# A change to a kernel

A Trainium2 kernel in Tile for eight cores. Each change is traced through the code before it is run; then its result is given, and at the end why.

## The inputs

From the reference program:

~~~python
D_MODEL = 2048
BATCH = 1
SEQ = 256
DEPTH = 2
CHUNK = 64
N_MIXERS = 2
N_HEADS = 16
HEAD_DIM = D_MODEL // N_HEADS
Q_BLOCK = 128
SGU_CHUNK = 128
SGU_WIDTH = D_MODEL
SGU_GROUPS = 16
SGU_GROUP_DIM = SGU_WIDTH // SGU_GROUPS
D_FF = 4 * D_MODEL
N_FOX = (DEPTH + 1) // 2
N_SGU = DEPTH // 2
EPS = 1e-6
NEG_INF = -1e30
kernel_name = "fox_gmlp_interleaved_hybrid"
_drawn_inputs = setup_float32
def setup_float32(seed: int = 0) -> dict:
    key = jax.random.key(0)
    ks = jax.random.split(key, 20)
    f32 = jnp.float32
    d_in = D_MODEL ** -0.5
    x = jax.random.normal(ks[0], (BATCH, SEQ, D_MODEL), f32)
    g_mix = 1.0 + 0.05 * jax.random.normal(ks[1], (DEPTH, D_MODEL), f32)
    g_mlp = 1.0 + 0.05 * jax.random.normal(ks[2], (DEPTH, D_MODEL), f32)
    fox_w_in = d_in * jax.random.normal(ks[3], (N_FOX, D_MODEL, 3 * D_MODEL + N_HEADS), f32)
    fox_b_f = jnp.linspace(2.0, 6.0, N_HEADS, dtype=f32)[None, :] + 0.1 * jax.random.normal(ks[4], (N_FOX, N_HEADS), f32)
    fox_g_q = 1.0 + 0.05 * jax.random.normal(ks[5], (N_FOX, HEAD_DIM), f32)
    fox_g_k = 1.0 + 0.05 * jax.random.normal(ks[6], (N_FOX, HEAD_DIM), f32)
    fox_w_out = d_in * jax.random.normal(ks[7], (N_FOX, D_MODEL, D_MODEL), f32)
    sgu_w_in = d_in * jax.random.normal(ks[8], (N_SGU, D_MODEL, 2 * SGU_WIDTH), f32)
    sgu_b_in = 0.02 * jax.random.normal(ks[9], (N_SGU, 2 * SGU_WIDTH), f32)
    sgu_g_v = 1.0 + 0.05 * jax.random.normal(ks[10], (N_SGU, SGU_GROUPS, SGU_GROUP_DIM), f32)
    sgu_w_s = 0.5 * SGU_CHUNK ** -0.5 * jax.random.normal(ks[11], (N_SGU, SGU_GROUPS, SGU_CHUNK, SGU_CHUNK), f32)
    sgu_b_s = 1.0 + 0.1 * jax.random.normal(ks[12], (N_SGU, SGU_GROUPS, SGU_CHUNK), f32)
    sgu_w_out = SGU_WIDTH ** -0.5 * jax.random.normal(ks[13], (N_SGU, SGU_WIDTH, D_MODEL), f32)
    mlp_w1 = d_in * jax.random.normal(ks[14], (DEPTH, D_MODEL, D_FF), f32)
    mlp_w2 = 0.5 * D_FF ** -0.5 * jax.random.normal(ks[15], (DEPTH, D_FF, D_MODEL), f32)
    return {"x": x, "g_mix": g_mix, "g_mlp": g_mlp,
            "fox_w_in": fox_w_in, "fox_b_f": fox_b_f, "fox_g_q": fox_g_q, "fox_g_k": fox_g_k, "fox_w_out": fox_w_out,
            "sgu_w_in": sgu_w_in, "sgu_b_in": sgu_b_in, "sgu_g_v": sgu_g_v, "sgu_w_s": sgu_w_s, "sgu_b_s": sgu_b_s, "sgu_w_out": sgu_w_out,
            "mlp_w1": mlp_w1, "mlp_w2": mlp_w2}
def setup_float32(seed=0):
    import zlib
    import numpy as np
    out = dict(_drawn_inputs(seed))
    spreads = {}
    factors = {'fox_g_q': 3.941, 'fox_g_k': 4.481, 'sgu_b_in': 5.017, 'sgu_g_v': 6.966}
    for name, (base, spread) in spreads.items():
        noise = np.random.default_rng([zlib.crc32(name.encode()), seed]).standard_normal(out[name].shape)
        drawn = base * np.exp(spread * noise) if base else spread * noise
        out[name] = __import__('jax').numpy.asarray(drawn.astype(out[name].dtype))
    for name, factor in factors.items():
        out[name] = (out[name] * factor).astype(out[name].dtype)
    return out
def setup_inputs():
    return {k: jnp.asarray(v).astype(jnp.bfloat16) for k, v in setup_float32(0).items()}
~~~

## The kernel

This version passes the check below.

~~~python
import concourse.bass as bass
from concourse import mybir
from concourse.masks import make_identity
BF = mybir.dt.bfloat16
F32 = mybir.dt.float32
AF = mybir.ActivationFunctionType
OP = mybir.AluOpType
AX = mybir.AxisListType
RG = [list(range(8))]
ALL = ("core_a", "core_b", "hbm")
P = 128
D = 2048
KT = 16
EPS = 1e-6
NEG = -1e30
DEPTH_DMA = 4
def input_shard_spec():
    return {
        "g_mlp": (None, ALL),
        "fox_b_f": (None, ALL),
        "fox_w_out": (None, None, ALL),
        "sgu_g_v": (None, ALL, None),
        "sgu_w_s": (None, ALL, None, None),
        "sgu_b_s": (None, ALL, None),
        "sgu_w_out": (None, None, ALL),
        "mlp_w1": (None, None, ALL),
    }
def kernel(tc, ins, outs):
    nc = tc.nc
    with (
        tc.sbuf_pool(name="cst", bufs=1) as cst,
        tc.sbuf_pool(name="wts", bufs=3) as wts,
        tc.sbuf_pool(name="wk", bufs=2) as wk,
        tc.psum_pool(name="acc", bufs=3) as accp,
        tc.psum_pool(name="wm", bufs=1) as wmp,
        tc.psum_pool(name="sm", bufs=4) as smp,
    ):
        def cb(shape, dt, name):
            return cst.tile(shape, dt, name=name)
        ORDER = ["o", "xg1", "a2a0", "xg2", "g", "xg3", "fin"]
        PIECES = [(0, 96), (96, 112), (208, 48)]
        NQ = len(PIECES)
        rbuf = [[cb([P, 8, 256], BF, f"r{i}_{c}") for i in range(3)] for c in range(2)]
        recv = {("fw", 0): cb([P, 8, 2 * KT], BF, "fw")[:]}
        for i, n in enumerate(ORDER):
            for c in range(2):
                t = rbuf[c][2 if n == "fin" else i % 3]
                recv[n, c] = t[:]
                if c == 1 and n == "fin":
                    del recv[n, c]
                    for q, (o, w) in enumerate(PIECES):
                        recv[f"fin{q}", c] = t[:].rearrange("p a b -> p (a b)")[:, 8 * o:8 * (o + w)].rearrange("p (s f) -> p s f", s=8)
                if n.startswith("xg"):
                    del recv[n, c]
                    th = t[:].rearrange("p a b -> p (a b)").rearrange("p (j s f) -> p j s f", j=2, s=8)
                    for j in range(2):
                        recv[f"{n}h{j}", c] = th[:, j]
                    recv["s" + n, c] = cb([P, 8, 2], BF, f"r_s{n}{c}")[:]
        axb = [cb([P, 8, 256], BF, f"ax{i}") for i in range(4)]
        for c in range(2):
            for t in range(4):
                tl = rbuf[c][1 - t][:] if t < 2 else axb[2 * c + t - 2][:]
                recv[f"ax{t}", c] = tl
        dmas = []
        DEP = mybir.DependencyInfo(mybir.DependencyClass.Sync, mybir.DependencyReason.DATA)
        def chain(i, small=False, depth=DEPTH_DMA):
            if len(dmas) >= depth:
                tc.add_manual_dep(i.ins, dmas[-depth].ins.name, DEP, reason="dma depth")
            if not small:
                dmas.append(i)
        x0 = ins["x"][0]
        rows0 = cb([KT, P], BF, "rows0")
        nc.scalar.dma_start(out=rows0[:], in_=ins["g_mix"][0].rearrange("(k p) -> k p", p=P))
        gqk_r = cb([1, 2, P], BF, "gqk_r")
        bf_b = cb([P, 2], BF, "bf_b")
        fwm = cb([P, 2, KT], BF, "fwm")
        xt = []
        for c in range(2):
            xt.append(wk.tile([P, D], BF, name=f"x{c}", tag="b4", bufs=4))
        def load_x(c):
            for h in range(2):
                chain(nc.sync.dma_start(out=xt[c][:, h * 1024:(h + 1) * 1024], in_=x0[c * P:(c + 1) * P, h * 1024:(h + 1) * 1024]))
        load_x(0)
        load_x(1)
        pid = nc.sync.partition_id()
        def group():
            t = wts.tile([P, 4, 4096], BF, name="w", tag="w")
            return t
        pending = []
        PUMP = {
            ("o", 0): 3, ("xg1", 0): 13, ("xg1", 1): 17, ("a2a0", 0): 3, ("xg2", 0): 1, ("sxg2", 0): 13, ("g", 0): 8, ("xg3", 0): 3,
            ("a2a0", 1): 7, ("xg2", 1): 2, ("sxg2", 1): 13, ("g", 1): 4, ("xg3", 1): 1000,
        }
        def release(key, gate):
            pump(PUMP.get(key, 0), gate)
        def pump(n, gate=None):
            for _ in range(min(n, len(pending))):
                i = pending.pop(0)()
                if gate is not None:
                    tc.add_manual_dep(i.ins, gate.ins.name, DEP, reason="dma gate")
                gate = None
        def load_w(t, i, src, nsplit=4, extra=()):
            k, n = src.shape[1], src.shape[2]
            tv = t[:, i, :].rearrange("p (k n) -> p k n", k=k)
            st = k // nsplit
            def piece(j):
                d = nc.sync.dma_start(out=tv[:, j * st:(j + 1) * st, :], in_=src[:, j * st:(j + 1) * st, :])
                chain(d, depth=nsplit - 1 if nsplit > 4 else 4)
                if j < len(extra):
                    chain(nc.sync.dma_start(out=extra[j][0], in_=extra[j][1]), True)
                return d
            for j in range(nsplit):
                pending.append(lambda j=j: piece(j))
            return tv
        wqv = ins["fox_w_in"][0].rearrange("(k p) n -> p k n", p=P)
        g0 = group()
        NR = 8
        rows = cb([NR, P], BF, "rows")
        xs = cb([P, 2, 256], BF, "xs")
        extra = [
            [
                (fwm[:], ins["fox_w_in"][0, bass.ds(pid * 256, 256), 6144:6160].rearrange("(k p) n -> p k n", p=P)),
                (gqk_r[:, 0, :], ins["fox_g_q"][0].unsqueeze(0)),
                (gqk_r[:, 1, :], ins["fox_g_k"][0].unsqueeze(0)),
                (bf_b[:], ins["fox_b_f"][0].partition_broadcast(P)),
            ],
            [
                (rows[0:2, :], ins["g_mlp"][0].rearrange("(k p) -> k p", p=P)),
                (rows[2:4, :], ins["g_mix"][1, bass.ds(pid * 256, 256)].rearrange("(k p) -> k p", p=P)),
                (rows[4:6, :], ins["g_mlp"][1].rearrange("(k p) -> k p", p=P)),
            ],
            [(rows[6:8, :], ins["sgu_b_s"][0])],
        ]
        w_qkv = [load_w(g0, i, wqv[:, :, bass.ds(pid * 256 + 2048 * i, 256)], extra=extra[i], nsplit=4) for i in range(3)]
        pump(12)
        ident = cb([P, P], BF, "ident")
        make_identity(nc, ident[:])
        ones1 = cb([P, 1], BF, "ones1")
        nc.vector.memset(ones1[:], 1.0)
        tl = cb([P, 1], F32, "tl")
        nc.scalar.activation(tl[:], ones1[:], AF.Ln)
        euler = cb([P, 4], F32, "euler")
        nc.vector.memset(euler[:], 2.718281828459045)
        mhalf = cb([P, 4], F32, "mhalf")
        nc.vector.memset(mhalf[:], -0.5)
        ones = cb([P, P], BF, "ones")
        nc.vector.memset(ones[:], 1.0)
        ucum = cb([P, P], BF, "ucum")
        nc.gpsimd.affine_select(out=ucum[:], in_=ones[:], pattern=[[1, P]], compare_op=OP.is_ge, fill=0.0, base=0, channel_multiplier=-1)
        zer = cb([P, P], BF, "zer")
        nc.vector.memset(zer[:], 0.0)
        pidg = nc.gpsimd.partition_id()
        pidv = nc.vector.partition_id()
        mask = cb([P, P], BF, "mask")
        nc.gpsimd.affine_select(out=mask[:], in_=zer[:], pattern=[[-1, P]], compare_op=OP.is_ge, fill=NEG, base=0, channel_multiplier=1)
        rD = float(D) ** 0.5
        rH = float(P) ** 0.5
        wg_ps = wmp.tile([P, 3, P], F32, name="warm")
        warm_ps, gqk_ps = wg_ps[:, 0, :], wg_ps[:, 1:3, :]
        gt0 = cb([P, KT], F32, "gt0")
        gt = cb([P, NR], F32, "gt")
        gqk = cb([P, 2, P], F32, "gqk")
        def warm(n):
            for _ in range(n):
                nc.tensor.matmul(warm_ps, lhsT=ones[:], rhs=ones[:], start=True, stop=True)
        def setup_g0():
            t = smp.tile([P, KT], BF, name="sm_g0", tag="sm")
            nc.tensor.transpose(t[:], rows0[:], ident[0:KT, 0:KT])
            nc.vector.tensor_scalar(gt0[:], t[:], rD, None, OP.mult)
        def setup_gqk():
            nc.tensor.matmul(gqk_ps, lhsT=ones[0:1, :], rhs=gqk_r[:], start=True, stop=True)
            return gqk_ps
        def setup_gqk2(t):
            nc.vector.tensor_scalar(gqk[:, 0, :], t[:, 0, :], rH * float(P) ** -0.5, None, OP.mult)
            nc.vector.tensor_scalar(gqk[:, 1, :], t[:, 1, :], rH, None, OP.mult)
        def setup_gt():
            t = smp.tile([P, NR], BF, name="sm_gt", tag="sm")
            nc.tensor.transpose(t[:], rows[:], ident[0:NR, 0:NR])
            nc.vector.tensor_scalar(gt[:, 0:6], t[:, 0:6], rD, None, OP.mult)
            nc.vector.tensor_copy(gt[:, 6:8], t[:, 6:8])
        w_fo = load_w(g0, 3, ins["fox_w_out"][0].rearrange("(k p) n -> p k n", p=P), nsplit=4)
        gv_b = cb([P, 2, P], BF, "gv_b")
        bin_b = cb([P, 2, 256], BF, "bin_b")
        ws = cb([P, 2, P], BF, "ws")
        sgu_consts = [
            (gv_b[:], ins["sgu_g_v"][0].partition_broadcast(P)),
            (bin_b[:], ins["sgu_b_in"][0].rearrange("(s n) -> s n", s=2)[:, bass.ds(pid * 256, 256)].partition_broadcast(P)),
            (ws[:], ins["sgu_w_s"][0].rearrange("g t s -> t g s")),
        ]
        def load_mlp(l):
            v1 = ins["mlp_w1"][l].rearrange("(k p) n -> p k n", p=P)
            ga = group()
            a = [load_w(ga, t, v1[:, :, t * 256:(t + 1) * 256], nsplit=4 + 4 * l) for t in range(4)]
            gb = group()
            if l == 0:
                v2 = ins["mlp_w2"][0, bass.ds(pid * 1024, 1024)].rearrange("(k p) n -> p k n", p=P)
                return a, [load_w(gb, t, v2[:, :, t * 512:(t + 1) * 512]) for t in range(4)], gb
            v2 = ins["mlp_w2"][1].rearrange("(s t j p) n -> p s t j n", s=8, t=4, j=2)[:, :, :, :, bass.ds(pid * 256, 256)]
            for t in range(4):
                for c in range(8):
                    def piece(t=t, c=c):
                        d = nc.sync.dma_start(out=gb[:, t, c * 512:(c + 1) * 512].rearrange("p (j n) -> p j n", j=2), in_=v2[:, c, t])
                        chain(d, depth=7)
                        return d
                    pending.append(piece)
            return a, gb[:].rearrange("p t (s j n) -> p t s j n", s=8, j=2)
        gvb = cb([P, 2, P], F32, "gvb")
        wsT = cb([P, 2, P], BF, "wsT")
        def setup_sgu():
            nc.vector.tensor_scalar(gvb[:], gv_b[:], rH, None, OP.mult)
            wsT_ps = smp.tile([P, 2, P], BF, name="sm_ws", tag="sm")
            for g in range(2):
                nc.tensor.transpose(wsT_ps[:, g, :], ws[:, g, :], ident[:])
            nc.vector.tensor_copy(wsT[:], wsT_ps[:])
            for g in range(2):
                nc.gpsimd.affine_select(out=wsT[:, g, :], in_=wsT[:, g, :], pattern=[[1, P]], compare_op=OP.is_ge, fill=0.0, base=0, channel_multiplier=-1)
        w_mlp = [load_mlp(0), None]
        siv = ins["sgu_w_in"][0].rearrange("(k p) n -> p k n", p=P)
        gs = group()
        w_si = [None, None]
        for i, sl in enumerate((1, 0)):
            w_si[sl] = load_w(gs, i, siv[:, :, bass.ds(pid * 256 + 2048 * sl, 256)], extra=sgu_consts if i == 0 else ())
        w_so = load_w(gs, 2, ins["sgu_w_out"][0].rearrange("(k p) n -> p k n", p=P))
        w_mlp[1] = load_mlp(1)
        pump(6)
        all_recv = [t[:] for r in rbuf + [axb] for t in r] + [t for k, t in recv.items() if k[0][0] == "s" or k[0] == "fw"]
        kT = cb([P, 2, 256], BF, "kT")
        v_all = cb([P, 2, 256], BF, "v_all")
        sp_all = cb([P, 2, 2, 2], BF, "sp_all")
        res = [None, None]
        with tc.collective(replica_groups=RG, shared_outs=all_recv, sems=len(recv)) as cc:
            sem = {k: cc.sems[i] for i, k in enumerate(recv)}
            def exchange(key, src):
                dst = recv[key]
                if key[0].startswith("a2a"):
                    n = cc.remote_dma_broadcast_einops(dst, src, remote_sem=sem[key], rearrange="R p S f -> S p R f")
                else:
                    n = cc.remote_dma_broadcast_einops(dst, src, remote_sem=sem[key], repeat="R p f -> S p R f")
                cc.wait_inc(sem[key], n, acquire=[dst])
                return dst
            def copy_xs(c):
                nc.gpsimd.tensor_copy(xs[:, c, :], xt[c][:, bass.ds(pidg * 256, 256)])
            def gain_res(c, x, gcol):
                rg = wk.tile([P, 2, P], F32, name=f"rg{c}", bufs=1)
                for j in range(2):
                    nc.scalar.activation(rg[:, j, :], x[:, j, :], AF.Copy, scale=gt[:, gcol + j:gcol + j + 1])
                R["rg", c] = rg
            def stage_res(c):
                t = smp.tile([P, 2, P], BF, name="sm_xr", tag="sm")
                for j in range(2):
                    nc.tensor.transpose(t[:, j, :], xs[:, c, j * P:(j + 1) * P], ident[:])
                xr = wk.tile([P, 2, P], BF, name=f"xr{c}", bufs=1)
                nc.scalar.copy(xr[:], t[:])
                R["xn", c] = xr
                gain_res(c, t, 0)
            def mean_sq(ss, name):
                e = wk.tile([P, 1], F32, name="e" + name)
                nc.vector.tensor_scalar(e[:], ss, D * EPS, None, OP.add)
                return e
            def rsqrt(x, name, n=1):
                r = wk.tile([P, n], F32, name=name)
                nc.gpsimd.tensor_tensor(r[:], x, mhalf[:, 0:n], OP.pow)
                return r
            bulk = []
            busy = []
            R = {}
            def add(g):
                bulk.append(g)
                return g
            def fill(us, w=0.0):
                if busy:
                    return
                busy.append(1)
                while us > 0 and bulk:
                    t = next(bulk[0], None)
                    if t is None:
                        bulk.pop(0)
                    else:
                        us -= t
                busy.pop()
                warm(int(min(us, w) / 0.066))
            def until(g):
                while g in bulk:
                    fill(0.001)
            def run(g):
                for _ in g:
                    pass
            def stage_xs(c):
                ss2 = wk.tile([P, 2], F32, name="ss2")
                junk = w_mlp[0][2][:, 3, 0:2048].rearrange("p (h n) -> p h n", h=2)
                R["ss2", c] = ss2
                for h in range(2):
                    xh = xt[c][:, h * 1024:(h + 1) * 1024]
                    nc.scalar.activation(junk[:, h, :], xh, AF.Square, accum_out=ss2[:, h:h + 1])
            def stage_e(c):
                e = wk.tile([P, 1], F32, name="e0")
                nc.vector.scalar_tensor_tensor(e[:], R["ss2", c][:, 0:1], D * EPS, R["ss2", c][:, 1:2], OP.add, OP.add)
                R["e", c] = e
                R["rs", c] = rsqrt(e[:], "rs0")
                pe = wk.tile([P, 1], F32, name="pe")
                nc.vector.tensor_scalar(pe[:], e[:], P * EPS, None, OP.mult)
                R["pe", c] = pe
            def stage_x(c, nw=0):
                xgT = wk.tile([P, KT, P], BF, name="xgT", tag="b4", bufs=4)
                R["x", c] = xgT
                for b in range(4):
                    t = smp.tile([P, 4, P], BF, name="sm_xt", tag="sm")
                    for j in range(4):
                        k = b * 4 + j
                        nc.tensor.transpose(t[:, j, :], xt[c][:, k * P:(k + 1) * P], ident[:])
                    nc.vector.tensor_tensor(xgT[:, b * 4:b * 4 + 4, :], t[:], gt0[:, b * 4:b * 4 + 4].unsqueeze(2).to_broadcast([P, 4, P]), OP.mult)
                    warm(nw)
                    yield 0.27
            def mm_x(o, xgT, w, t=0.131, nw=0):
                for k in range(KT):
                    nc.tensor.matmul(o, lhsT=xgT[:, k, :], rhs=w[:, k, :], start=(k == 0), stop=(k == KT - 1))
                    if k % 4 == 3:
                        warm(nw)
                    if k < KT - 1:
                        yield t
            z = wk.tile([P, 2, 2], F32, name="z")
            def stage_z(c):
                ps = smp.tile([P, KT], F32, name="sm_z", tag="sm")
                run(mm_x(ps[:], R["x", c], R["fw"]))
                nc.vector.scalar_tensor_tensor(z[:, c, :], ps[:, bass.ds(pidv * 2, 2)], R["rs", c][:], bf_b[:], OP.mult, OP.add)
            def stage_gate_a():
                az = wk.tile([P, 2, 2], F32, name="az")
                nc.vector.scalar_tensor_tensor(az[:], z[:], -1.0, z[:], OP.mult, OP.min)
                mz = wk.tile([P, 2, 2], F32, name="mz")
                nc.vector.tensor_scalar(mz[:], z[:], -1.0, 0.0, OP.mult, OP.max)
                ez = wk.tile([P, 4], F32, name="ez")
                nc.gpsimd.tensor_tensor(ez[:], euler[:], az[:].rearrange("p a b -> p (a b)"), OP.pow)
                R["g"] = (mz, ez)
            def stage_gate_b():
                mz, ez = R["g"]
                lz = wk.tile([P, 2, 2], F32, name="lz")
                nc.scalar.activation(lz[:].rearrange("p a b -> p (a b)"), ez[:], AF.Ln, bias=1.0)
                R["g"] = (mz, lz)
            def stage_sp():
                mz, az = R["g"]
                sp = wk.tile([P, 2, 2], F32, name="sp")
                nc.vector.tensor_tensor(sp[:], mz[:], az[:], OP.add)
                nc.vector.tensor_copy(sp_all[:, :, :, 0], sp[:])
                nc.vector.tensor_tensor(sp_all[:, :, :, 1], sp[:], sp_all[:, :, :, 0], OP.subtract)
            def dummy_exp():
                dm = wk.tile([P, 1], F32, name="dm")
                nc.scalar.activation(dm[:], R["g"][1][:, 0, 0:1], AF.Exp, scale=-1.0)
            def stage_bias(c):
                s = accp.tile([P, 2, 256], F32, name="acc_s", tag="acc")
                for h in range(2):
                    nc.tensor.matmul(s[:, h, c * P:(c + 1) * P], lhsT=ident[:], rhs=mask[:], start=(h == 0), stop=False, skip_group_check=True)
                    for cs in range(c + 1):
                        for part in range(2):
                            l = sp_all[:, cs, h, part:part + 1].to_broadcast([P, P])
                            nc.tensor.matmul(s[:, h, cs * P:(cs + 1) * P], lhsT=l, rhs=ucum[:], start=False, stop=False, skip_group_check=True)
                            if cs < c:
                                nc.tensor.matmul(s[:, h, c * P:(c + 1) * P], lhsT=l, rhs=ones[:], start=False, stop=False, skip_group_check=True)
                return s
            def stage_q(c, i, nw=0):
                ps = accp.tile([P, 2, P], F32, name="acc_qk", tag="acc")
                R["qkp", c, i] = ps
                yield from mm_x(ps[:], R["x", c], w_qkv[i], nw=nw)
                yield 0.131
            def chain_sq(c, i):
                ps = R["qkp", c, i]
                sq = wk.tile([P, 2, P], F32, name="sq")
                s2 = wk.tile([P, 2], F32, name="s2")
                for h in range(2):
                    nc.scalar.activation(sq[:, h, :], ps[:, h, :], AF.Square, accum_out=s2[:, h:h + 1])
                R["s2", c, i] = s2
            def chain_pow(c, i):
                t2 = wk.tile([P, 2], F32, name="t2")
                nc.vector.tensor_scalar(t2[:], R["s2", c, i][:], R["pe", c][:], None, OP.add)
                R["sc2", c, i] = rsqrt(t2[:], "sc2", 2)
                zg = wk.tile([P, 2, P], F32, name="zg")
                nc.vector.tensor_tensor(zg[:], R["qkp", c, i][:], gqk[:, i:i + 1, :].to_broadcast([P, 2, P]), OP.mult)
                R["zg", c, i] = zg
            def chain_mul(c, i):
                qk = wk.tile([P, 2, P], BF, name=f"qk{i}")
                nc.vector.tensor_tensor(qk[:], R["zg", c, i][:], R["sc2", c, i][:].unsqueeze(2).to_broadcast([P, 2, P]), OP.mult)
                R["qk", c, i] = qk
            def stage_qT(c, i):
                qk = R["qk", c, i]
                tp = smp.tile([P, 2, P], BF, name="sm_qkT", tag="sm")
                for h in range(2):
                    nc.tensor.transpose(tp[:, h, :], qk[:, h, :], ident[:])
                if i == 0:
                    qT = wk.tile([P, 2, P], BF, name="qT")
                    nc.vector.tensor_copy(qT[:], tp[:])
                    return qT
                nc.vector.tensor_copy(kT[:, :, c * P:(c + 1) * P], tp[:])
            def stage_v(c, nw=0):
                ps = accp.tile([P, 256], F32, name="acc_v", tag="acc")
                yield from mm_x(ps[:], R["x", c], w_qkv[2], nw=nw)
                nc.scalar.activation(v_all[:, c, :], ps[:], AF.Copy, scale=R["rs", c][:])
                yield 0.131
            def attn_scores(c, qT, s):
                nk = (c + 1) * P
                for h in range(2):
                    nc.tensor.matmul(s[:, h, 0:nk], lhsT=qT[:, h, :], rhs=kT[:, h, 0:nk], start=False, stop=(h == 1), skip_group_check=True)
                nm = wk.tile([P, 2], F32, name="nm")
                nc.vector.tensor_reduce(nm[:], s[:, :, 0:nk], AX.X, OP.max, negate=True)
                p = wk.tile([P, 2, 256], BF, name="p")
                l = wk.tile([P, 2], F32, name="l")
                for h in range(2):
                    nc.scalar.activation(p[:, h, 0:nk], s[:, h, 0:nk], AF.Exp, bias=nm[:, h:h + 1], accum_out=l[:, h:h + 1])
                R["p", c] = (p, l)
            def attn_norm(c):
                p, l = R["p", c]
                nk = (c + 1) * P
                rl = wk.tile([P, 2], F32, name="rl")
                nc.vector.reciprocal(rl[:], l[:])
                for h in range(2):
                    nc.vector.tensor_scalar(p[:, h, 0:nk], p[:, h, 0:nk], rl[:, h:h + 1], None, OP.mult)
                R["p", c] = p
            def attn_pT(c, dve=False):
                p = R["p", c]
                pt = smp.tile([P, 2, 2, P], BF, name="sm_pT", tag="sm")
                for h in range(2):
                    for b in range(c + 1):
                        nc.tensor.transpose(pt[:, h, b, :], p[:, h, b * P:(b + 1) * P], ident[:])
                pT = wk.tile([P, 2, 2, P], BF, name="pT")
                i = (nc.vector.tensor_copy if dve else nc.scalar.copy)(pT[:, :, 0:c + 1, :], pt[:, :, 0:c + 1, :])
                R["pT", c] = pT
                return i
            def attn_o(c):
                pT = R["pT", c]
                o = smp.tile([P, 2, P], F32, name="sm_o", tag="sm")
                for h in range(2):
                    for b in range(c + 1):
                        i = nc.tensor.matmul(o[:, h, :], lhsT=v_all[:, b, h * P:(h + 1) * P], rhs=pT[:, h, b, :], start=(b == 0), stop=(b == c))
                release(("o", c), i)
                oT = wk.tile([P, 256], BF, name="oT")
                nc.scalar.copy(oT[:], o[:].rearrange("p a b -> p (a b)"))
                r = exchange(("o", c), oT[:])
                if c == 1:
                    gl = wk.tile([P, 1], F32, name="gl")
                    nc.scalar.activation(gl[:], oT[:, 0:1], AF.Gelu_apprx_tanh)
                return r
            def post_half(c, j, ps, gcol, key, opened=False):
                pay = wk.tile([P, P], BF, name=f"pay{j}")
                g = gt[:, gcol + j:gcol + j + 1]
                if j == 0:
                    R["xo", c] = R["xn", c]
                    R["xn", c] = wk.tile([P, 2, P], F32, name=f"xn{c}")
                    R["sqx", c] = wk.tile([P, 2, P], BF, name="sqx")
                xn = R["xn", c][:, j, :]
                if opened:
                    nc.scalar.activation(pay[:], ps[:], AF.Copy, scale=g)
                else:
                    nc.vector.scalar_tensor_tensor(pay[:], ps[:], g, R["rg", c][:, j, :], OP.mult, OP.add)
                r = exchange((f"{key}h{j}", c), pay[:])
                if opened:
                    nc.scalar.copy(xn, ps[:])
                else:
                    nc.vector.tensor_tensor(xn, ps[:], R["xo", c][:, j, :], OP.add)
                nc.scalar.activation(R["sqx", c][:, j, :], ps[:] if opened else xn, AF.Square)
                return r
            def post(c, r, key, f):
                sqx = R["sqx", c]
                f()
                st = smp.tile([P, 1], F32, name="sm_st", tag="sm")
                for j in range(2):
                    nc.tensor.matmul(st[:], lhsT=sqx[:, j, :], rhs=ones1[:], start=(j == 0), stop=(j == 1))
                sth = wk.tile([P, 2], BF, name="sth")
                nc.vector.tensor_copy(sth[:, 0:1], st[:])
                i = nc.vector.tensor_tensor(sth[:, 1:2], st[:], sth[:, 0:1], OP.subtract)
                release(("s" + key, c), i)
                rst = exchange(("s" + key, c), sth[:])
                xn = R["xn", c]
                if key != "xg3":
                    gain_res(c, xn, {"xg1": 2, "xg2": 4}[key])
                if key == "xg3" or (key == "xg1" and c == 1):
                    hi = wk.tile([P, 2, P], BF, name=f"hi{c}", bufs=1)
                    lo = wk.tile([P, 2, P], BF, name=f"lo{c}", bufs=1)
                    nc.scalar.copy(hi[:], xn[:])
                    nc.vector.tensor_tensor(lo[:], xn[:], hi[:], OP.subtract)
                    res[c] = [hi, lo]
                R[key, c] = (r, rst)
            def gathered_ss(r, name):
                ss = wk.tile([P, 1], F32, name=name)
                nc.vector.tensor_reduce(ss[:], r, AX.XY, OP.add)
                return ss
            def xk(r, k):
                if type(r) is list:
                    return r[k % 2][:, k // 2, :]
                return r[:, k // 2, (k % 2) * P:(k % 2) * P + P]
            HALVES = [list(range(0, KT, 2)), list(range(1, KT, 2))]
            def stage_proj(c, r, w, gcol, key, f):
                rr = []
                for j in range(2):
                    ps = smp.tile([P, P], F32, name="sm_pr", tag="sm")
                    for k in range(KT):
                        i = nc.tensor.matmul(ps[:], lhsT=w[:, k, j * P:(j + 1) * P], rhs=xk(r, k), start=(k == 0), stop=(k == KT - 1))
                    rr.append(post_half(c, j, ps, gcol, key))
                release((key, c), i)
                post(c, rr, key, f)
            def send_ax(c, t):
                R["ax", c, t] = exchange((f"ax{t}", c), R["aq", c, t][:].rearrange("p a b -> p (a b)"))
            def mlp1(c, l, key, ts=range(4)):
                w1 = w_mlp[l][0]
                r = R[key, c][0]
                if l == 0 and 0 in ts:
                    R["a", c] = wk.tile([P, 8, P], BF, name="aT")
                for t in ts:
                    ps = accp.tile([P, 2, P], F32, name="acc_h", tag="acc")
                    if t == 0:
                        order = [(j, k) for hk in HALVES for j in range(2) for k in hk]
                    else:
                        order = [(j, k) for j in range(2) for k in range(KT)]
                    for n, (j, k) in enumerate(order):
                        nc.tensor.matmul(ps[:, j, :], lhsT=w1[t][:, k, j * P:(j + 1) * P], rhs=xk(r, k), start=(n == 0), stop=(n == 2 * KT - 1), skip_group_check=True)
                        if n < 2 * KT - 1:
                            yield 0.066
                    rl = wk.tile([P, 2, P], F32, name="relu")
                    nc.scalar.activation(rl[:], ps[:], AF.Relu)
                    if l == 0:
                        aq = R["a", c][:, 2 * t:2 * t + 2, :]
                        nc.vector.tensor_tensor(aq, rl[:], rl[:], OP.mult)
                    else:
                        aq = wk.tile([P, 2, P], BF, name="aq", bufs=4)
                        nc.vector.tensor_tensor(aq[:], rl[:], rl[:], OP.mult)
                        R["aq", c, t] = aq
                        if c == 1 and t == 3:
                            hold = wk.tile([P, 1], BF, name="hold")
                            nc.gpsimd.tensor_copy(hold[:], w_mlp[1][1][:, 3, 5, 0, 0:1])
                            for a in range(4):
                                send_ax(c, a)
                    yield 0.066
            def mlp2(c, l, key):
                w2 = w_mlp[l][1]
                aT = R["a", c]
                part = wk.tile([P, 8, 256], BF, name="part", tag="b4", bufs=4)
                rsq = wk.tile([P, 1], F32, name="rsq")
                for t in range(4):
                    for u in range(2 if t == 3 else 1):
                        n = 256 if t == 3 else 512
                        ps = accp.tile([P, n], F32, name="acc_y", tag="acc")
                        for h in range(8):
                            i = nc.tensor.matmul(ps[:], lhsT=aT[:, h, :], rhs=w2[t][:, h, u * n:(u + 1) * n], start=(h == 0), stop=(h == 7))
                            if u == 1 and h == 7:
                                release(("a2a%d" % l, c), i)
                            if h < 7:
                                yield 0.263 * n / 512
                        if t == 0:
                            ss = gathered_ss(R[key, c][1], "ssm")
                            e = mean_sq(ss[:], "em")
                            nc.vector.reciprocal(rsq[:], e[:])
                        o = part[:, 2 * t + u:2 * t + u + n // 256, :].rearrange("p a b -> p (a b)")
                        if t < 3 or u == 1:
                            nc.scalar.activation(o, ps[:], AF.Copy, scale=rsq[:])
                        else:
                            nc.vector.tensor_scalar(o, ps[:], rsq[:], None, OP.mult)
                        if u == 1:
                            R["p", c] = exchange(("a2a%d" % l, c), part[:])
                        yield 0.263 * n / 512
            def stage_resT(c):
                ps = smp.tile([P, 256], F32, name="sm_f", tag="sm")
                for j in range(2):
                    for n, part in enumerate(res[c]):
                        nc.tensor.matmul(ps[:, j * P:(j + 1) * P], lhsT=part[:, j, :], rhs=ident[:], start=(j == 0 and n == 0), stop=(j == 1 and n == 1), skip_group_check=True)
                rT = wk.tile([P, 256], F32, name="rT", tag="zg")
                nc.scalar.copy(rT[:], ps[:])
                R["rT", c] = rT
            def stage_rsq(c):
                rsq = wk.tile([P, 1], F32, name="rsq")
                ss = gathered_ss(R["xg3", c][1], "ssm")
                e = mean_sq(ss[:], "em")
                nc.vector.reciprocal(rsq[:], e[:])
                R["rsq", c] = rsq
            def mlp2_cols(c, o, w, key):
                w2 = w_mlp[1][1]
                ps = accp.tile([P, w], F32, name="acc_y", tag="acc")
                for t in range(4):
                    for r in range(8):
                        for j in range(2):
                            last = (t, r, j) == (3, 7, 1)
                            nc.tensor.matmul(ps[:], lhsT=R["ax", c, t][:, r, j * P:(j + 1) * P], rhs=w2[:, t, r, j, o:o + w], start=(t == r == j == 0), stop=last)
                            if not last:
                                yield 0.131 * w / 256
                of = wk.tile([P, w], BF, name=f"of{w}")
                nc.vector.scalar_tensor_tensor(of[:], ps[:], R["rsq", c][:], R["rT", c][:, o:o + w], OP.mult, OP.add)
                f = exchange((key, c), of[:])
                nc.sync.dma_start(out=outs[0][0, c * P:(c + 1) * P, :].rearrange("p (a b) -> p a b", a=8)[:, :, o:o + w], in_=f)
                yield 0.131 * w / 256
            def stage_red(c, gcol, key, f):
                r = R["p", c]
                rr = []
                if c == 1:
                    x = slice(P, 2 * P)
                    sm = wk.tile([P, P], F32, name="fsumh")
                    shi = wk.tile([P, P], BF, name="shi")
                    slo = wk.tile([P, P], BF, name="slo")
                    nc.vector.tensor_reduce(sm[:], r.rearrange("p s f -> p f s")[:, x, :], AX.X, OP.add)
                    nc.vector.tensor_copy(shi[:], sm[:])
                    nc.vector.tensor_tensor(slo[:], sm[:], shi[:], OP.subtract)
                for j in range(2):
                    x = slice(j * P, (j + 1) * P)
                    if j == c == 1:
                        fill(1.4)
                    ps = smp.tile([P, P], F32, name="sm_rd", tag="sm")
                    opened = j == 0 and c == 1
                    terms = [(shi[:], ident[:]), (slo[:], ident[:])] if j == c == 1 else [(r[:, q, x], ident[:]) for q in range(8)]
                    if opened:
                        terms = [(ident[:], p[:, j, :]) for p in res[c]] + terms
                    for n, (lh, rh) in enumerate(terms):
                        i = nc.tensor.matmul(ps[:], lhsT=lh, rhs=rh, start=(n == 0), stop=(n == len(terms) - 1))
                    rr.append(post_half(c, j, ps, gcol, key, opened))
                release((key, c), i)
                post(c, rr, key, f)
            def sgu_in(c):
                r, rst = R["xg2", c]
                ss = gathered_ss(rst, "sss")
                rs = rsqrt(mean_sq(ss[:], "es")[:], "rss")
                h = wk.tile([P, 2, 256], F32, name="h", bufs=1)
                uv = wk.tile([P, 2, 256], F32, name="uv", bufs=1)
                R["uv", c] = uv
                for i in (1, 0):
                    ps = accp.tile([P, 256], F32, name="acc_uv", tag="acc")
                    for n, k in enumerate(HALVES[0] + HALVES[1]):
                        nc.tensor.matmul(ps[:], lhsT=xk(r, k), rhs=w_si[i][:, k, :], start=(n == 0), stop=(n == KT - 1))
                        if n < KT - 1:
                            yield 0.131
                    nc.vector.scalar_tensor_tensor(h[:, i, :], ps[:], rs[:], bin_b[:, i, :], OP.mult, OP.add)
                    nc.scalar.activation(uv[:, i, :], h[:, i, :], AF.Gelu_apprx_tanh)
                    if i == 1:
                        sv = wk.tile([P, 2], F32, name="sv")
                        vs = wk.tile([P, 2, P], F32, name="vs", tag="sq")
                        for g in range(2):
                            vg = uv[:, 1, g * P:(g + 1) * P]
                            nc.vector.scalar_tensor_tensor(vs[:, g, :], vg, 1.0, vg, OP.mult, OP.mult, accum_out=sv[:, g:g + 1])
                        tv = wk.tile([P, 2], F32, name="tv")
                        nc.vector.tensor_scalar(tv[:], sv[:], P * EPS, None, OP.add)
                        rv = rsqrt(tv[:], "rv", 2)
                    else:
                        vn = wk.tile([P, 2, P], BF, name="vn")
                        R["vn", c] = vn
                        for g in range(2):
                            nc.vector.scalar_tensor_tensor(vn[:, g, :], uv[:, 1, g * P:(g + 1) * P], rv[:, g:g + 1], gvb[:, g, :], OP.mult, OP.mult)
                    yield 0.131
            def sgu_mix(c):
                vn, uv = R["vn", c], R["uv", c]
                mx = smp.tile([P, 2, P], F32, name="sm_mx", tag="sm")
                gated = wk.tile([P, 2, P], BF, name="gated")
                R["gated", c] = gated
                for g in range(2):
                    nc.tensor.matmul(mx[:, g, :], lhsT=wsT[:, g, :], rhs=vn[:, g, :], start=True, stop=True)
                for g in range(2):
                    nc.vector.scalar_tensor_tensor(gated[:, g, :], mx[:, g, :], gt[:, 6 + g:7 + g], uv[:, 0, g * P:(g + 1) * P], OP.add, OP.mult)
            def sgu_out(c):
                gated = R["gated", c]
                tp = smp.tile([P, 2, P], BF, name="sm_gT", tag="sm")
                for g in range(2):
                    i = nc.tensor.transpose(tp[:, g, :], gated[:, g, :], ident[:])
                release(("g", c), i)
                gT = wk.tile([P, 256], BF, name="gT")
                (nc.scalar.copy if c == 1 else nc.vector.tensor_copy)(gT[:], tp[:].rearrange("p a b -> p (a b)"))
                R["g", c] = exchange(("g", c), gT[:])
            def f(us, w=0.0):
                return lambda: fill(us, w)
            with tc.manual_schedule(engines={mybir.EngineType.PE, mybir.EngineType.Activation, mybir.EngineType.DVE, mybir.EngineType.Pool, mybir.EngineType.SP}):
                fwa = exchange(("fw", 0), fwm[:].rearrange("p a b -> p (a b)"))
                R["fw"] = fwa.rearrange("p r (a b) -> p (r a) b", b=KT)
                warm(22)
                stage_xs(0)
                stage_xs(1)
                setup_g0()
                run(stage_x(0))
                def step(g, n):
                    for _ in range(n):
                        next(g, None)
                qa = stage_q(0, 0)
                xb = stage_x(1)
                stage_e(0)
                step(xb, 1)
                warm(6)
                step(qa, 4)
                step(xb, 1)
                warm(2)
                step(qa, 4)
                step(xb, 1)
                warm(2)
                step(qa, 4)
                stage_e(1)
                step(xb, 2)
                setup_gqk2(setup_gqk())
                step(qa, 5)
                chain_sq(0, 0)
                stage_z(0)
                chain_pow(0, 0)
                stage_z(1)
                stage_gate_a()
                chain_mul(0, 0)
                stage_gate_b()
                qb = stage_q(1, 0)
                ka = stage_q(0, 1)
                step(ka, 17)
                stage_sp()
                qTa = stage_qT(0, 0)
                chain_sq(0, 1)
                chain_pow(0, 1)
                dummy_exp()
                sa = stage_bias(0)
                add(qb)
                fill(1.2)
                chain_mul(0, 1)
                stage_qT(0, 1)
                va = stage_v(0)
                bulk.insert(0, va)
                fill(0.4)
                attn_scores(0, qTa, sa)
                until(va)
                attn_norm(0)
                copy_xs(0)
                copy_xs(1)
                attn_pT(0, True)
                fill(0.4)
                oa = attn_o(0)
                until(qb)
                chain_sq(1, 0)
                chain_pow(1, 0)
                chain_mul(1, 0)
                setup_gt()
                kb = add(stage_q(1, 1))
                stage_res(0)
                until(kb)
                chain_sq(1, 1)
                chain_pow(1, 1)
                vb = stage_v(1)
                def b_out():
                    chain_mul(1, 1)
                    qTb = stage_qT(1, 0)
                    sb = stage_bias(1)
                    stage_qT(1, 1)
                    add(vb)
                    fill(0.4)
                    attn_scores(1, qTb, sb)
                    attn_norm(1)
                    until(vb)
                    stage_res(1)
                stage_proj(0, oa, w_fo, 0, "xg1", b_out)
                ma = add(mlp1(0, 0, "xg1", (0, 1)))
                fill(1.0)
                attn_pT(1)
                fill(1.1)
                ob = attn_o(1)
                until(ma)
                run(mlp1(0, 0, "xg1", (2,)))
                add(mlp1(0, 0, "xg1", (3,)))
                stage_proj(1, ob, w_fo, 0, "xg1", f(1.0))
                add(mlp1(1, 0, "xg1", (0, 1)))
                while bulk:
                    until(bulk[0])
                m0a = mlp2(0, 0, "xg1")
                step(m0a, 30)
                m0b1 = mlp1(1, 0, "xg1", (2,))
                step(m0b1, 6)
                run(m0a)
                def middle(c, l, us):
                    fill(us[0])
                    if c == 0:
                        setup_sgu()
                    stage_red(c, 2, "xg2", f(us[1]))
                    if c == 1:
                        send_ax(0, 0)
                    fill(us[2])
                    run(sgu_in(c))
                    fill(us[3])
                    sgu_mix(c)
                    fill(us[4])
                    sgu_out(c)
                    if c == 1:
                        send_ax(0, 1)
                    fill(us[5])
                    stage_proj(c, R["g", c], w_so, 4, "xg3", f(us[6]))
                    fill(us[7])
                add(m0b1)
                add(mlp1(1, 0, "xg1", (3,)))
                m0b = add(mlp2(1, 0, "xg1"))
                middle(0, 0, (2.8, 1.0, 1.0, 1.4, 0.9, 2.8, 1.0, 1.0))
                until(m0b)
                add(mlp1(0, 1, "xg3"))
                m1a = add(mlp2_cols(0, 0, 256, "fin"))
                middle(1, 0, (2.9, 1.5, 0.4, 1.1, 0.8, 2.1, 1.0, 0.2))
                stage_rsq(0)
                stage_resT(0)
                send_ax(0, 2)
                send_ax(0, 3)
                run(mlp1(1, 1, "xg3"))
                stage_rsq(1)
                stage_resT(1)
                until(m1a)
                cols = [mlp2_cols(1, o, w, f"fin{q}") for q, (o, w) in enumerate(PIECES)]
                step(cols[0], 48)
                step(cols[1], 16)
                for g in cols:
                    run(g)
~~~

## The check

Each version is built for the chip and then run in the instruction-level simulator with its race detector on. The run must end, and the outputs must be finite and agree with the reference within bounds. A version can fail by a data race, a semaphore race, a deadlock, NaN or inf, wrong values, a read of memory that it has not written, or a refusal by the build. The simulator fills memory that was never written with NaN and refuses most reads of bytes that still belong to an earlier tile. Tile gives a tile its slot at its first write; tiles of one tag take their slots in the order in which the code first writes them, while other ready work may be reordered; a deadlock over slots is found when the kernel is built. The race detector takes semaphore waits and drains, with what follows from them, as order. Queue order serves between TensorE's matmuls and transposes, except in the row-tile case below; on another engine it does not order a compute instruction's write after an earlier compute instruction's read, whatever the distance. It also counts as data races, when nothing orders them, two engines on one PSUM bank and 32-partition quadrant, reads included; two matmuls from different row tiles of one tiling mode into one bank and quadrant; and two Pool instructions in which different Q7 cores both read or both write the same 16 partitions, the cores being counted from each operand's start partition. A wait on an engine's compute instruction covers its earlier compute instructions. Most reads of SBUF or PSUM bytes last written under another tensor's name are refused, padding included.

## Change 1, to the kernel above

~~~diff
--- before.py
+++ after.py
@@ -89,7 +89,7 @@
         pending = []
         PUMP = {
             ("o", 0): 3, ("xg1", 0): 13, ("xg1", 1): 17, ("a2a0", 0): 3, ("xg2", 0): 1, ("sxg2", 0): 13, ("g", 0): 8, ("xg3", 0): 3,
-            ("a2a0", 1): 7, ("xg2", 1): 2, ("sxg2", 1): 13, ("g", 1): 4, ("xg3", 1): 1000,
+            ("a2a0", 1): 7, ("xg2", 1): 2, ("sxg2", 1): 14, ("g", 1): 3, ("xg3", 1): 1000,
         }
         def release(key, gate):
             pump(PUMP.get(key, 0), gate)
@@ -524,7 +524,7 @@
                         if c == 1 and t == 3:
                             hold = wk.tile([P, 1], BF, name="hold")
                             nc.gpsimd.tensor_copy(hold[:], w_mlp[1][1][:, 3, 5, 0, 0:1])
-                            for a in range(4):
+                            for a in range(3):
                                 send_ax(c, a)
                     yield 0.066
             def mlp2(c, l, key):
@@ -790,8 +790,11 @@
                 stage_rsq(1)
                 stage_resT(1)
                 until(m1a)
+                send_ax(1, 3)
+                send_ax(1, 3)
                 cols = [mlp2_cols(1, o, w, f"fin{q}") for q, (o, w) in enumerate(PIECES)]
-                step(cols[0], 48)
-                step(cols[1], 16)
+                for _ in range(3):
+                    step(cols[0], 16)
+                    step(cols[1], 16)
                 for g in cols:
                     run(g)
~~~

### Trace

1. The hunks in order.
   - `PUMP`: `("sxg2", 1)` goes 13 to 14 and `("g", 1)` 4 to 3. This touches the gates of weight DMAs into the `w` slots.
   - `mlp1`: the loop over `send_ax(c, a)` covers `range(3)`, so the send of `aq` 3 leaves it.
   - Tail: `send_ax(1, 3)` is written twice after `until(m1a)`. This touches `recv["ax3", 1]`, its semaphore, and `aq`.
   - Tail: `step` of `cols[0]` and `cols[1]` becomes three alternating rounds of 16. This touches tag `acc` and the `ax` reads.

2. `PUMP`: does a weight piece now overwrite live data? The queue holds 12 qkv + 4 fo + 16 + 16 + 12 + 32 + 32 = 124 pieces. 18 are issued by the two plain pumps. The releases up to `("xg2", 1)` add 3+13+17+3+1+13+8+3+7+2 = 70, giving 88. `("sxg2", 1)` then reaches 102 instead of 101, and `("g", 1)` reaches 105 both ways. Pieces 93 to 124 are layer 1's `gb`, the sixth group, in the slot of layer 0's `gb`. Its last reader is `mlp2(1, 0, ...)`, finished before `post` of `stage_red(1)` because that takes `R["p", 1]`. Piece 102 is one of the group's own pieces. Tile tracks the slot and the `chain` dependencies. Closed.

3. `range(3)`: sends 0, 1, 2 for c = 1 follow `hold`. Each uses its own `aq`: `bufs=4`, with four first writes for c = 0 and four for c = 1. The c = 0 sends are all written before `run(mlp1(1, 1, "xg3"))`, so slot reuse has its readers in place. `aq` 3 for c = 1 is written in `mlp1` before the tail sends it, and no later `aq` takes its slot. Closed.

4. Stepping: can the interleaving read `ax3` early or collide in PSUM? Each generator makes 4*8*2 = 64 matmuls, one per step. 48 steps cover t = 0, 1, 2; step 49 begins t = 3. Both `send_ax(1, 3)` calls are written before the generators are created, so `R["ax", 1, 3]` exists. The accumulators are `acc_y` tiles of 96 and 112 fp32, each in its own bank, with `bufs=3`; a third piece makes three. Groups open together sit in separate banks, so `start` of one does not clear the other's bits. Closed.

5. Tail, first call: `exchange` broadcasts to `recv["ax3", 1]`, which is `axb[3]`, used by no other key. All eight cores write their slice of every core's `axb[3]`, and `cc.wait_inc(sem[key], n, acquire=[dst])` waits for n more on that key's semaphore. Sound alone.

6. Tail, second call: same key, same `dst`, same `sem[key]`. The construction gives one semaphore per key, `sems=len(recv)`, and in every other call each key is exchanged once. The question is whether something holds a core's second broadcast until every receiver has passed its first wait.
   - At best, on core A, the second broadcast writes `dst` after A's own first `wait_inc`, since Tile sees the acquire of `dst`. That tells A that all eight first slices reached A.
   - It does not tell A that all eight reached B. Take core C's first broadcast: landed at A, still in flight to B. A passes its first wait and sends again, and A's second increment reaches B.
   - B's count can then hold seven cores' first shares plus A's second share, which is n, while C's first has not arrived. The first wait on B is met by different increments.
   - No exchange or barrier stands between the two calls. The DMA page of the Trainium skill warns of this: transfers in flight sharing one semaphore can fill the count, and one semaphore per in-flight slot is needed.

7. Does the second wait, cumulative over 2n, mend this? The payload is identical and the matmuls come after both acquires, so the final values would be right. The first wait still has an ambiguous set of increments, which is the fault by itself. Two unordered writes of the same slice of `axb[3]` are a possible data race beside it; which local or remote completion the sender observes is inside the builder and left out.

8. Ranking: the repeated use of `sem["ax3", 1]` by eight cores with nothing between the rounds is the certain fault. The double write of `axb[3]` is second. Values would agree and no wait lacks increments, so a hang is not expected. Forecast: a semaphore race at the doubled `send_ax(1, 3)`.

Verdict before the run: it fails with a semaphore race (chance of passing: 6 in 100).

### Result

The version failed with a data race.

~~~text
concourse.bass_interp.WorkerRaceCondition: Worker process crashed during simulation: 1 (exit code 1), 2 (exit code 1), 3 (exit code 1), 5 (exit code 1), 6 (exit code 1), 7 (exit code 1), 8 (exit code 1)
Worker 1 raised bass_rust.RaceCondition: Multi-core race on ax3_128: prior op issued by core 3, current op issued by core 3 (detected on core 0)
WRITE(ax3_128) without proper synchronization with prior op WRITE(ax3_128) that updates collective_36_88 to 6, but this WRITE only waited on collective_36_88 >= 0.
Prior Instruction I-2049 :  PL RemoteDMABroadcastHostgenTriggerAnt wait:S[DMAHOSTGEN2_88]>=128 out=[dt.bfloat16@ax3_128_set:[[2048, 128], [1, 2048]]] in=[dt.bfloat16@aq_1983_set:[[256, 128], [1, 256]]] contiguous_bytes=512 remote_sem=137 remote_sem_name=collective_36_88 local_sem_update=SyncUpdate(sync_type='semaphore', id=152, ant_name='DMAHOSTGEN2_88', update_mode='sem-add-imm', update_value=16, update_reg=None) src_stride_d=0 src_stride_i=262144 src_stride_j=0 dst_stride_s=512 dst_stride_i=262144 dst_stride_j=0 dim_i=128 dim_j=1 dst_shared=False cce=0 cce_dtype=0 replica_group_size=8 port_p [cut]
Current Instruction I-2051 :  PL RemoteDMABroadcastHostgenTriggerAnt wait:S[DMAHOSTGEN2_88]>=144 out=[dt.bfloat16@ax3_128_set:[[2048, 128], [1, 2048]]] in=[dt.bfloat16@aq_1983_set:[[256, 128], [1, 256]]] contiguous_bytes=512 remote_sem=137 remote_sem_name=collective_36_88 local_sem_update=SyncUpdate(sync_type='semaphore', id=153, ant_name='DMAHOSTGEN3_88', update_mode='sem-add-imm', update_value=16, update_reg=None) src_stride_d=0 src_stride_i=262144 src_stride_j=0 dst_stride_s=512 dst_stride_i=262144 dst_stride_j=0 dim_i=128 dim_j=1 dst_shared=False cce=0 cce_dtype=0 replica_group_size=8 port [cut]
Prior Instruction Traceback:
File "kernel.py", line 793, in kernel
send_ax(1, 3)
File "kernel.py", line 499, in send_ax
R["ax", c, t] = exchange((f"ax{t}", c), R["aq", c, t][:].rearrange("p a b -> p (a b)"))
File "kernel.py", 
~~~

## Trying a fix

Step 7 found it: I-2049 and I-2051 are core 3's two sends for `send_ax(1, 3)`, both writing `ax3_128` on core 0, and the current write waited only for `collective_36_88 >= 0`. One send must go; the deferred first one carries the whole payload.

~~~diff
--- before.py
+++ after.py
@@ -792,5 +792,4 @@
                 until(m1a)
                 send_ax(1, 3)
-                send_ax(1, 3)
                 cols = [mlp2_cols(1, o, w, f"fin{q}") for q, (o, w) in enumerate(PIECES)]
                 for _ in range(3):
~~~

Each key is again exchanged once, so `axb[3]` gets one write per sender and its semaphore one round of 16. The kept send still follows `aq` 3, hence the reads of `xg3`, so the `fin` pieces that reuse `rbuf[1][2]` stay ordered through `ax3`. The send now comes after the `fin` of c = 0, which does not need it. The new piece counts and the stepping could hide a second fault, but steps 2 and 4 hold, so the risk is small. Chance of passing: 93 in 100.

The patched version passed the check.

The run confirms that one push per key clears the race and that no second fault was hidden, with the new piece counts and the alternating steps in place; the patched version was not run on a chip. The patch cures the fault and adds no order. It gives up only the repeated send: the deferral past `until(m1a)`, the `PUMP` counts and the stepping stay. Deleting either of the two identical lines is the same repair.

## Why change 1 failed

The deciding rule, from the message, is that a sender's second write, by another instruction, of the same bytes of a peer's buffer must be ordered after the arrival of its first there. As called here, `cc.wait_inc` executes nothing and orders this core's own later accesses to `dst`. Before the change each sender wrote a peer's `axb[3]` once, under its only key, so that buffer needed no such order.

On a chip only the checker objects: both pushes carry the same bytes from an unchanged `aq`, and the matmuls read `ax3` after both announced counts (16 + 16 = 32). Not run.

The trace in hindsight. Step 6 found the doubled `exchange` and that "B's count can then hold seven cores' first shares plus A's second share". The matmuls come after both announcements. Its "At best" ordering of the second push is behind the sender's own count, which speaks only of what reached that core.

Step 7 held the right fault, "Two unordered writes of the same slice", but called it possible and left it to unseen completion details. Step 8 then ranked the double write second and called the semaphore fault certain. The patched version has neither.

The counts in step 2 recount correctly: 124 pieces, 88, 102 and 105.

To carry over. When a change makes a core push twice into the same bytes of a peer's buffer, under one key or two, check whether anything from each peer orders the second push after the first has landed there. `cc.wait_inc` on the first push's own count alone does not, since that count speaks only of what of this push reached this core.
